# A change to a kernel

A Trainium2 kernel in raw Bass. Each change is traced through the code before it is run; then its result is given, and at the end why.

## The inputs

From the reference program:

~~~python
D_MODEL = 1024
BATCH = 1
SEQ = 256
DEPTH = 2
CONV_WIDTH = D_MODEL // 2
CONV_GROUPS = 8
CONV_K = 3
HEAD_DIM = 64
ATT_WIDTH = D_MODEL - CONV_WIDTH
ATT_HEADS = ATT_WIDTH // HEAD_DIM
IN_WIDTH = 3 * CONV_WIDTH + 3 * ATT_WIDTH
MOBA_BLOCK = 256
MOBA_TOPK = 3
QUERY_CHUNK = 32
ROPE_THETA = 10000.0
N_GROUPS = 4
EXPERTS_PER_GROUP = 4
N_EXPERTS = N_GROUPS * EXPERTS_PER_GROUP
TOP_K_IN_GROUP = 2
D_FF_EXPERT = D_MODEL // 4
EPS = 1e-6
NEG = -1e30
kernel_name = "hymba_conv_moba_hmoe_adaln"
_drawn_inputs = setup_inputs
def setup_inputs(seed: int = 0) -> dict:
    key = jax.random.key(seed)
    ks = jax.random.split(key, 24)
    f32 = jnp.float32
    D, L = D_MODEL, DEPTH
    def nrm(k, shape, s):
        return jax.random.normal(k, shape, f32) * s
    x = jax.random.normal(ks[0], (BATCH, SEQ, D), f32)
    c = jax.random.normal(ks[1], (BATCH, D), f32)
    offset = jax.random.randint(ks[2], (BATCH, 1), 0, 4096, dtype=jnp.int32)
    positions = offset + jnp.arange(SEQ, dtype=jnp.int32)[None, :]
    return {
        "x": x,
        "c": c,
        "positions": positions,
        "norm1_g": 1.0 + nrm(ks[3], (L, D), 0.02),
        "norm2_g": 1.0 + nrm(ks[4], (L, D), 0.02),
        "w_ada": nrm(ks[5], (L, D, 6 * D), 0.5 * D ** -0.5),
        "b_ada": nrm(ks[6], (L, 6 * D), 0.02),
        "w_in": nrm(ks[7], (L, D, IN_WIDTH), D ** -0.5),
        "conv_w": nrm(ks[8], (L, CONV_K, CONV_WIDTH), CONV_K ** -0.5),
        "q_norm_g": 1.0 + nrm(ks[9], (L, HEAD_DIM), 0.02),
        "k_norm_g": 1.0 + nrm(ks[10], (L, HEAD_DIM), 0.02),
        "conv_out_g": 1.0 + nrm(ks[11], (L, CONV_WIDTH), 0.02),
        "attn_out_g": 1.0 + nrm(ks[12], (L, ATT_WIDTH), 0.02),
        "w_out": nrm(ks[13], (L, D, D), D ** -0.5),
        "w_router_group": nrm(ks[14], (L, D, N_GROUPS), D ** -0.5),
        "b_router_group": nrm(ks[15], (L, N_GROUPS), 0.01),
        "w_router_expert": nrm(ks[16], (L, D, N_EXPERTS), D ** -0.5),
        "b_router_expert": nrm(ks[17], (L, N_EXPERTS), 0.01),
        "w_gate": nrm(ks[18], (L, N_EXPERTS, D, D_FF_EXPERT), D ** -0.5),
        "w_up": nrm(ks[19], (L, N_EXPERTS, D, D_FF_EXPERT), D ** -0.5),
        "w_down": nrm(ks[20], (L, N_EXPERTS, D_FF_EXPERT, D), D_FF_EXPERT ** -0.5),
    }
def setup_inputs(seed=0):
    import zlib
    import numpy as np
    out = dict(_drawn_inputs(seed))
    spreads = {}
    factors = {'norm1_g': 4.453,
     'norm2_g': 4.272,
     'q_norm_g': 8.0,
     'k_norm_g': 8.0,
     'conv_out_g': 6.026,
     'attn_out_g': 6.671,
     'b_router_group': 6.695,
     'b_router_expert': 8.0}
    for name, (base, spread) in spreads.items():
        noise = np.random.default_rng([zlib.crc32(name.encode()), seed]).standard_normal(out[name].shape)
        drawn = base * np.exp(spread * noise) if base else spread * noise
        out[name] = __import__('jax').numpy.asarray(drawn.astype(out[name].dtype))
    for name, factor in factors.items():
        out[name] = (out[name] * factor).astype(out[name].dtype)
    return out
~~~

## The kernel

This version passes the check below. Parts that the changes do not touch are left out, as marked.

~~~python
from contextlib import ExitStack
import concourse.bass as bass
import numpy as np
from concourse import mybir
ALU = mybir.AluOpType
ACT = mybir.ActivationFunctionType
AX = mybir.AxisListType
F32 = mybir.dt.float32
F32R = mybir.dt.float32r
I32 = mybir.dt.int32
P = 128
EPS = 1e-6
# ... lines 13 to 23 left out
PASSES = ((0, 0), (0, 1), (1, 0))
def trunk(nc, x, c, positions, norm1_g, norm2_g, w_ada, b_ada, w_in, conv_w, q_norm_g, k_norm_g,
          conv_out_g, attn_out_g, w_out, w_rg, b_rg, w_re, b_re, w_gate, w_up, w_down, out):
    _, S, D = x.shape
    L = norm1_g.shape[0]
    CW = conv_out_g.shape[1]
    AW = attn_out_g.shape[1]
    HD = q_norm_g.shape[1]
    H = AW // HD
    NE, _, F = w_gate.shape[1:]
    NG = w_rg.shape[2]
    EG = NE // NG
    NR = NG + NE
    T = S // P
    KD = D // P
# ... lines 39 to 52 left out
    IN_ORDER = (3, 4, 5, 0, 1, 2)
    with ExitStack() as ctx:
        def sb(name, shape, dt=F32):
            return ctx.enter_context(nc.sbuf_tensor(name, shape, dt))
        def sem(name):
            return ctx.enter_context(nc.semaphore(name))
        ps = ctx.enter_context(nc.psum_tensor("ps", [P, 8, 512], F32))
# ... lines 60 to 65 left out
        act_hi = sb("act_hi", [P, KD, S], F32R)
        act_lo = sb("act_lo", [P, KD, S], F32R)
        tokmaj = sb("tokmaj", [P, T, D])
        qkT = sb("qkT", [P, 2, H // 2, S])
        v_sb = sb("v_sb", [P, T, AW])
        cb = sb("cb", [P, KC, S])
        cc = sb("cc", [P, KC, S])
        cg = sb("cg", [P, KC, S + 2])
        work = sb("work", [P, 2, 4, 384])
        wflat = work[:, :, :, :].rearrange("p a b c -> p (a b c)")
        hf = wflat[:, 0:KD * S].rearrange("p (k s) -> p k s", k=KD)
        slots_i = wflat[:, 1024:1024 + P].bitcast(I32)
        ident = sb("ident", [P, P])
        ones = sb("ones", [P, P])
# ... lines 80 to 83 left out
        g_norm = sb("g_norm", [P, 2, L, KD])
        g_qk = sb("g_qk", [P, L, 2, HD])
        g_conv = sb("g_conv", [P, L, KC])
        g_attn = sb("g_attn", [P, L, KC])
        w_conv = sb("w_conv", [P, L, 3, KC])
        r_w = wflat[:, 0:L * KD * NR].rearrange("p (l k n) -> p l k n", l=L, k=KD)
        r_hi = sb("r_hi", [P, L, KD, NR], F32R)
        r_lo = sb("r_lo", [P, L, KD, NR], F32R)
        r_b = sb("r_b", [P, L, NR])
# ... lines 93 to 99 left out
        mod_b = sb("mod_b", [P, L, 6, KD])
        stat = sb("stat", [P, 64])
        rt = sb("rt", [P, 10, T, NR])
        rank = sb("rank", [P, NE])
        combine = sb("combine", [P, T, NE])
        sil = wflat[:, 0:2 * F].rearrange("p (b f) -> p b f", b=2)
        hid = wflat[:, 2 * F:4 * F].rearrange("p (b f) -> p b f", b=2)
# ... lines 107 to 112 stand in the diff
        before = sb("before", [P, P])
        slots = sb("slots", [P, P])
        slot_of = sb("slot_of", [P, T, NG])
        cw = sb("cw", [P, NE])
        over = sb("over", [P, NG])
        over_any = sb("over_any", [P, 2])
        over_i = sb("over_i", [P, L, 2], I32)
# ... lines 120 to 143 left out
        xT_done = sem("xT_done")
        hf_ready = sem("hf_ready")
        act_ready = sem("act_ready")
# ... lines 147 to 166 left out
        yatt_root = sem("yatt_root")
        yatt_ready = sem("yatt_ready")
        row_done = sem("row_done")
# ... lines 170 to 181 stand in the diff
        comb_ready = sem("comb_ready")
        cw_done = sem("cw_done")
        gather_done = sem("gather_done")
        hg_ready = sem("hg_ready")
        group_ready = sem("group_ready")
        y_ready = sem("y_ready")
        scatter_done = sem("scatter_done")
        scatter_used = sem("scatter_used")
# ... lines 190 to 211 left out
        dve_step = sem("dve_step")
        pool_step = sem("pool_step")
        def gu_unit(e, half):
# ... lines 215 to 220 stand in the diff
        for l in range(L):
            vectors += [(l, 2), (l, 3), (l, 4), (l, 5)] + ([(l + 1, 0), (l + 1, 1)] if l + 1 < L else [])
        place_of = {v: q for q, v in enumerate(vectors)}
        stream = [("a", j) for j in range(8)] + [("w", n) for n in range(RING)]
        quarters = 8
        for l in range(L):
            runs = [(2, 2), (2, 2), (2, 2), (2, 2), (4, 2), (4, 2)]
            if l + 1 < L:
# ... lines 229 to 236 left out
            if l + 1 < L:
# ... lines 238 to 250 left out
        NPAR = 9 + 4 * L
        @block.sync
        def _(sp):
            def weight(n):
                l, i = n // UL, n % UL
                raw_n = raw[:, slot_of_unit[("w", n)], :]
                if i < 12:
                    blk, half = IN_ORDER[i // 2], i % 2
                    return [(raw_n.rearrange("p (k n) -> p k n", k=4),
                             win_v[l, :, 4 * half:4 * half + 4, blk * 512:(blk + 1) * 512])]
# ... lines 261 to 264 left out
                for e in range(NE):
                    if i - 16 == down_unit(e):
                        return [(raw_n.rearrange("p (k n) -> p k n", k=2), down_v[l, e])]
                    for half in range(2):
                        if i - 16 == gu_unit(e, half):
                            dst = raw_n.rearrange("p (g k f) -> p g k f", g=2, k=4)
                            return [(dst[:, g, :, :], w[l, e, :, 4 * half:4 * half + 4, :])
                                    for g, w in enumerate((gate_v, up_v))]
# ... lines 273 to 311 left out
            sp.wait_ge(res_ready, L)
# ... lines 313 to 315 left out
        def _(pool):
            pool.memset(ident[:, :], 0.0).then_inc(pool_step, 1)
            pool.memset(mask[:, :], 0.0).then_inc(pool_step, 1)
            pool.memset(before[:, :], 0.0).then_inc(pool_step, 1)
# ... lines 320 to 338 left out
        def _(act):
            steps = [0]
            def link(ins):
                steps[0] += 1
                ins.then_inc(act_step, 1)
                act.wait_ge(act_step, steps[0])
# ... lines 345 to 366 left out
            def split(n):
                r = slot_of_unit[("w", n)]
                act.wait_ge(raw_full[r], landed[("w", n)])
                if n >= RING:
                    act.wait_ge(unit_used, n - RING + 1)
                act.activation(whi[:, n % RING, :], raw[:, r, :], ACT.Copy).then_inc(hi_done, 1)
# ... lines 373 to 375 left out
            def ada_out(v, b):
                q = place_of[v]
                act.wait_ge(acc_done, 2 * q + b + 1)
                if b == 0 and q > 0:
                    act.wait_ge(mod_used, q)
                act.activation(mod_rows[:, b * 512:(b + 1) * 512], ps[:, 6, :], ACT.Copy
                               ).then_inc(mod_evac, 1)
# ... lines 383 to 394 left out
            def norm_evac(m):
                act.wait_ge(mod_ready, m + 1)
                for bank in range(4):
                    act.wait_ge(xT_done, 4 * m + bank + 1)
# ... lines 399 to 402 left out
                    ins.then_inc(hf_ready, 1)
# ... lines 404 to 419 left out
            for l in range(L):
# ... lines 421 to 428 left out
                for w in range(2):
                    act.wait_ge(unit_used, n0 + 2 * w + 2)
                    bank = (4, 0)[w]
# ... lines 432 to 442 left out
                act.activation(v_sb[:, :, :], ps[:, 2:4, :], ACT.Copy).then_inc(proj_evac, 1)
# ... lines 444 to 451 left out
                ada_out((l, 3), 0)
                act.wait_ge(unit_used, n0 + 10)
                act.activation(cc[:, :, :], ps[:, 0:2, :].rearrange("p a (b s) -> p (a b) s", s=S),
                               ACT.Copy).then_inc(proj_evac, 1)
                ada_out((l, 3), 1)
                for w in range(2):
                    act.wait_ge(qkT_done, 2 * l + w + 1)
                    bank = (4, 0)[w]
                    act.activation(qkT[:, w, :, :],
                                   ps[:, bank:bank + 2, :].rearrange("p a (b s) -> p (a b) s", s=S),
                                   ACT.Copy).then_inc(qkT_ready, 1)
                    split(n0 + 12 + w)
                def exps(u):
                    act.wait_ge(max_ready, 4 * l + u + 1)
                    for h in (2 * u, 2 * u + 1):
                        for t in range(T):
                            cols = slice(0, P) if t == 0 else slice(P, 384)
                            ins = act.activation(work[:, h // 4, h % 4, cols], work[:, h // 4, h % 4, cols],
# ... lines 470 to 479 left out
                ada_out((l, 4), 0)
# ... lines 481 to 483 left out
                ada_out((l, 4), 1)
                split(n0 + 14)
                split(n0 + 15)
# ... lines 487 to 489 left out
                ada_out((l, 5), 0)
                exps(3)
                act.wait_ge(csum_done, l + 1)
                act.activation(cb[:, 0, :], ps[:, 4, 0:S], ACT.Sqrt, scale=1.0 / CW,
                               bias=eps_col).then_inc(croot, 1)
                pT_out(3)
                ada_out((l, 5), 1)
# ... lines 497 to 500 left out
                for j in range(KC):
                    ins = act.activation(hf[:, KC + j, :], ps[:, 4 + j // 2, (j % 2) * S:(j % 2 + 1) * S],
                                         ACT.Copy, scale=g_attn[:, l, j:j + 1])
                ins.then_inc(yf_ready, 1)
                if l + 1 < L:
                    ada_out((l + 1, 0), 0)
# ... lines 507 to 527 stand in the diff
                act.activation(rt[:, 8, :, 0:NG], rt[:, 8, :, 0:NG], ACT.Exp).then_inc(rexp_out, 1)
                act.wait_ge(rexp_in, 2 * l + 2)
                act.activation(stat[:, 36:38], stat[:, 36:38], ACT.Exp).then_inc(rexp_out, 1)
                split(n0 + 19)
                act.wait_ge(selT_done, l + 1)
                act.activation(selT, ps[:, 4:6, :].rearrange("p a (b s) -> p (a b) s", s=P)
                               .rearrange("p (g t) s -> p g t s", g=NG), ACT.Copy).then_inc(selT_ready, 1)
                split(n0 + 20)
# ... lines 536 to 553 left out
                with act.If(act.value_load(over_i[0:1, l, 0:1], min_val=0, max_val=1) > 0):
                    act.wait_ge(x_in, l + 1)
                    for k in range(KD):
                        act.activation(hg[:, k, :], ps[:, 6 + k // 4, (k % 4) * P:(k % 4 + 1) * P],
                                       ACT.Identity, scale=mod_t[:, 1, 1, k:k + 1],
                                       bias=mod_t[:, 1, 0, k:k + 1])
                    act.activation(selT[:, 0, :, :], ps[:, 1, 0:T * P].rearrange("p (t s) -> p t s", t=T),
# ... lines 561 to 572 left out
        def _(dve):
            steps = [0]
            def link(ins):
                steps[0] += 1
                ins.then_inc(dve_step, 1)
                dve.wait_ge(dve_step, steps[0])
# ... lines 579 to 583 left out
            def split(n):
                dve.wait_ge(hi_done, n + 1)
                dve.tensor_tensor(wlo[:, n % RING, :], raw[:, slot_of_unit[("w", n)], :],
                                  whi[:, n % RING, :].bitcast(F32), ALU.subtract).then_inc(lo_done, 1)
            def ahead(n):
                if n < NU:
                    split(n)
            def token_stat(m, t):
                dve.tensor_tensor_reduce(out=tokmaj[:, t, :], in0=res[:, t, :], in1=res[:, t, :],
                                         scale=1.0, scalar=0.0, op0=ALU.mult, op1=ALU.add,
# ... lines 594 to 616 left out
            link(dve.tensor_scalar(ang[:, 1, :, :], ang[:, 0, :, :], 1.0 / (2 * np.pi), TOP_MAGIC,
                                   ALU.mult, ALU.add))
            link(dve.tensor_scalar(ang[:, 2, :, :], ang[:, 1, :, :], -TOP_MAGIC, None, ALU.add))
            for part in (TWO_PI_A, TWO_PI_B, TWO_PI_C):
                link(dve.scalar_tensor_tensor(out=ang[:, 0, :, :], in0=ang[:, 2, :, :], scalar=-float(part),
                                              in1=ang[:, 0, :, :], op0=ALU.mult, op1=ALU.add))
            link(dve.tensor_scalar(ang[:, 1, :, :], ang[:, 0, :, :], float(np.pi / 2), None, ALU.add))
            link(dve.tensor_scalar(ang[:, 2, :, :], ang[:, 1, :, :], float(np.pi), None, ALU.is_gt))
            link(dve.scalar_tensor_tensor(out=ang[:, 1, :, :], in0=ang[:, 2, :, :], scalar=-float(2 * np.pi),
                                          in1=ang[:, 1, :, :], op0=ALU.mult, op1=ALU.add))
# ... lines 627 to 630 left out
            link(dve.tensor_tensor(r_lo[:, :, :, :], r_w[:, :, :, :], r_hi[:, :, :, :].bitcast(F32),
                                   ALU.subtract))
            dve.wait_ge(crep_ready, 4)
            def modulation(a):
                l, h = a // 2, a % 2
                dve.wait_ge(mod_used, place_of[(l, 3 * h + 1)] + 1)
                if a >= 2:
# ... lines 638 to 644 stand in the diff
                                         in1=g_norm[:, h, l, :], op0=ALU.add, op1=ALU.mult
                                         ).then_inc(mod_ready, 1)
            def gate_add(l, h):
                dve.wait_ge(mod_used, place_of[(l, 3 * h + 2)] + 1)
                dve.wait_ge(gate_bias, 32 * (l + 1))
                g2 = gates[:, h, :].rearrange("p (a b) -> p a b", a=2)
                dve.tensor_tensor(g2, g2, ps[:, 6:8, :], ALU.add).then_inc(gate_ready, 1)
            def activation_parts(m, banks):
                for bank in banks:
                    dve.wait_ge(hf_ready, 4 * m + bank + 1)
                    js = slice(2 * bank, 2 * bank + 2)
                    link(dve.tensor_copy(act_hi[:, js, :], hf[:, js, :]))
                    dve.tensor_tensor(act_lo[:, js, :], hf[:, js, :], act_hi[:, js, :].bitcast(F32),
                                      ALU.subtract).then_inc(act_ready, 1)
            def residual(l, t):
# ... lines 660 to 666 left out
                link(dve.tensor_tensor(res[:, t, :], res[:, t, :], tokmaj[:, t, :], ALU.add))
                token_stat(2 * l + 1, t)
            modulation(0)
            for l in range(L):
# ... lines 671 to 676 left out
                if l == 0:
                    split(0)
                activation_parts(2 * l, range(2, 4))
                if l == 0:
                    for n in range(1, RING):
                        split(n)
                for w in range(2):
                    for s in range(2):
                        for half in range(2):
                            hs = slice(half * HH, half * HH + HH)
# ... lines 687 to 690 left out
                split(n0 + 4)
                split(n0 + 5)
                split(n0 + 6)
                split(n0 + 7)
# ... lines 695 to 698 left out
                dve.tensor_reduce(stat[:, 4:36], wflat[:, 0:2048].rearrange("p (h d) -> p h d", d=HD),
                                  AX.X, ALU.add).then_inc(qk_sum, 1)
# ... lines 701 to 732 left out
                def softmax_max(u):
# ... lines 734 to 739 left out
                    for t in range(T):
                        cols = slice(0, P) if t == 0 else slice(P, 384)
# ... lines 742 to 761 left out
                for j in range(KC):
                    taps = [w_conv[:, l, k, j:j + 1] for k in range(3)]
                    link(dve.tensor_scalar(cc[:, j, :], cg[:, j, 0:S], taps[0], None, ALU.mult))
                    for k in (1, 2):
                        link(dve.scalar_tensor_tensor(out=cc[:, j, :], in0=cg[:, j, k:k + S], scalar=taps[k],
                                                      in1=cc[:, j, :], op0=ALU.mult, op1=ALU.add))
# ... lines 768 to 770 left out
                split(n0 + 14)
                split(n0 + 15)
# ... lines 773 to 781 left out
                link(dve.tensor_copy(act_hi[:, 0:KC, :], cc[:, :, :]))
                dve.tensor_tensor(act_lo[:, 0:KC, :], cc[:, :, :], act_hi[:, 0:KC, :].bitcast(F32),
                                  ALU.subtract).then_inc(ymc_ready, 1)
# ... lines 785 to 787 left out
                for t in range(T):
                    ins = dve.tensor_tensor_reduce(out=tokmaj[:, t, AW:2 * AW], in0=tokmaj[:, t, 0:AW],
                                                   in1=tokmaj[:, t, 0:AW], scale=1.0, scalar=0.0,
                                                   op0=ALU.mult, op1=ALU.add, accum_out=stat[:, t:t + 1])
# ... lines 792 to 800 left out
                link(dve.tensor_copy(act_hi[:, KC:KD, :], hf[:, KC:KD, :]))
                dve.tensor_tensor(act_lo[:, KC:KD, :], hf[:, KC:KD, :], act_hi[:, KC:KD, :].bitcast(F32),
                                  ALU.subtract).then_inc(yma_ready, 1)
                dve.wait_ge(gate_ready, 2 * l + 1)
                for t in range(T):
# ... lines 806 to 815 stand in the diff
                def wide(ap, n):
                    return ap.unsqueeze(2).to_broadcast([P, T, n])
                def first_max(values, n, top, onehot):
# ... lines 819 to 824 left out
                glog = lg[:, :, 0:NG]
                goh_c = rt[:, 6, :, 0:NG]
                goh, oh1, oh2, em = (rt[:, i, :, 0:n] for i, n in ((1, NG), (2, NE), (3, NE), (4, NE)))
                first_max(glog, NG, col(52), goh)
                dve.tensor_copy(goh_c, goh).then_inc(oh_ready, 1)
                dve.tensor_tensor(rt[:, 8, :, 0:NG], glog, wide(col(52), NG), ALU.subtract
                                  ).then_inc(rexp_in, 1)
                link(dve.tensor_scalar(slot_of[:, :, :], goh, -BIG, BIG, ALU.mult, ALU.add))
                dve.wait_ge(place_done, l + 1)
                link(dve.tensor_tensor(slot_of[:, :, :], slot_of[:, :, :],
                                       ps[:, 3, 0:T * NG].rearrange("p (t g) -> p t g", t=T), ALU.add))
                for g in range(NG):
# ... lines 837 to 847 stand in the diff
                dve.tensor_copy(over_i[:, l, :], over_any[:, :]).then_inc(over_known, 1)
                link(dve.tensor_scalar(rt[:, 5, :, 0:NG], goh, -1.0, -NEG, ALU.add, ALU.mult))
                for t in range(T):
                    e4 = [rt[:, i, t, 0:NE].rearrange("p (g e) -> p g e", e=EG) for i in (4,)][0]
                    link(dve.tensor_tensor(e4, rt[:, 0, t, NG:NR].rearrange("p (g e) -> p g e", e=EG),
                                           rt[:, 1, t, 0:NG].unsqueeze(2).to_broadcast([P, NG, EG]),
                                           ALU.mult))
                    link(dve.tensor_tensor(e4, e4, rt[:, 5, t, 0:NG].unsqueeze(2)
                                           .to_broadcast([P, NG, EG]), ALU.add))
                first_max(em, NE, col(54), oh1)
                link(dve.scalar_tensor_tensor(out=em, in0=oh1, scalar=10 * NEG, in1=em, op0=ALU.mult,
                                              op1=ALU.add))
# ... lines 860 to 872 stand in the diff
                        dve.wait_ge(scatter_done, T * (NG * l + g))
                    dve.tensor_tensor(y_sb.rearrange("p (a b) -> p a b", a=2), ps[:, 4:6, :],
                                      gates[:, 1, :].rearrange("p (a b) -> p a b", a=2), ALU.mult
                                      ).then_inc(y_ready, 1)
# ... lines 877 to 884 stand in the diff
                dve.wait_ge(rexp_out, 2 * l + 2)
                link(dve.tensor_scalar(col(60), stat[:, 36:38], 1.0, None, ALU.add))
                link(dve.tensor_tensor(col(60), col(60), col(58), ALU.mult))
                link(dve.reciprocal(col(60), col(60)))
                link(dve.tensor_tensor(stat[:, 38:40], stat[:, 36:38], col(60), ALU.mult))
                link(dve.tensor_tensor(oh1, oh1, wide(col(60), NE), ALU.mult))
# ... lines 891 to 899 stand in the diff
                    g = e // EG
                    dve.wait_ge(sil_done, E + 1)
                    if e >= 2:
# ... lines 903 to 912 left out
                    dve.tensor_tensor(hidT_lo[:, e % 2, :, :], ps[:, 2, 0:2 * P].rearrange("p (k s) -> p k s", k=2),
                                      hidT_hi[:, e % 2, :, :].bitcast(F32), ALU.subtract).then_inc(hidT_ready, 1)
# ... lines 915 to 923 left out
                with dve.If(dve.value_load(over_i[0:1, l, 0:1], min_val=0, max_val=1) > 0):
                    dve.wait_ge(scatter_used, T * NG * (l + 1))
                    dve.wait_ge(selT_ready, l + 1)
                    for t in range(T):
                        x_link(dve.tensor_tensor(rt[:, 7, t, 0:NG], slot_of[:, t, :], over[:, :], ALU.mult))
                    x_link(dve.tensor_scalar(rt[:, 9, 0, 0:NG], over[:, :], -BIG, BIG, ALU.mult, ALU.add))
                    for t in range(T):
                        x_link(dve.tensor_tensor(rt[:, 7, t, 0:NG], rt[:, 7, t, 0:NG], rt[:, 9, 0, 0:NG], ALU.add))
                    x_link(dve.tensor_reduce(over_any[:, 0:T], rt[:, 7, :, 0:NG], AX.X, ALU.min))
                    for t in range(T):
                        x_link(dve.tensor_scalar(sel[:, 0, t, :], slots[:, :], over_any[:, t:t + 1], -float(P),
                                               ALU.subtract, ALU.is_equal))
                        x_link(dve.tensor_tensor(rt[:, 9, t, 0:NE].rearrange("p (e g) -> p e g", g=NG),
                                               combine[:, t, :].rearrange("p (g e) -> p e g", g=NG),
                                               over[:, :].unsqueeze(1).to_broadcast([P, EG, NG]), ALU.mult))
                        ins = dve.tensor_reduce(rt[:, 7, t, 0:EG],
                                                rt[:, 9, t, 0:NE].rearrange("p (e g) -> p e g", g=NG),
                                                AX.X, ALU.add)
# ... lines 942 to 951 left out
                    dve.tensor_tensor(y_sb.rearrange("p (a b) -> p a b", a=2), ps[:, 4:6, :],
                                      gates[:, 1, :].rearrange("p (a b) -> p a b", a=2), ALU.mult
                                      ).then_inc(x_y, 1)
                    for t in range(T):
                        dve.wait_ge(x_back, T * l + t + 1)
                        row = res[:, t, :].rearrange("p (a b) -> p a b", a=2)
                        dve.tensor_tensor(row, row, ps[:, 6:8, :], ALU.add).then_inc(x_added, 1)
# ... lines 959 to 967 left out
        def _(pe):
# ... lines 969 to 972 left out
            def ada_acc(v, b):
                q = place_of[v]
                if q > 0 or b > 0:
                    pe.wait_ge(mod_evac, 2 * q + b)
                if b == 0 and q > 0 and vectors[q - 1][1] % 3 == 2:
                    pe.wait_ge(gate_ready, 2 * vectors[q - 1][0] + vectors[q - 1][1] // 3 + 1)
                for k in range(KD):
                    unit = ("a", 4 * q + 2 * b + k // 4)
                    if k % 4 == 0:
                        pe.wait_ge(raw_full[slot_of_unit[unit]], landed[unit])
                    w = raw[:, slot_of_unit[unit], (k % 4) * 512:(k % 4 + 1) * 512]
                    ins = pe.matmul(ps[32 * (k % 4):32 * (k % 4) + 32, 6, :], c_rep[:, k, :], w,
                                    start=(k < 4), stop=(k >= 4), skip_group_check=True)
                    if k == 3:
                        ins.then_inc(ada_used, 1)
                ins.then_inc(acc_done, 1)
            def ada_sum(v):
                q = place_of[v]
                kind = v[1] % 3
                pe.wait_ge(mod_evac, 2 * q + 2)
                if kind < 2:
                    for j in range(KD):
                        ins = pe.matmul(ps[:, 7, kind * KD + j:kind * KD + j + 1], mod_rows[:, j::KD],
                                        rowsel[:, 0:1], start=True, stop=True)
                else:
                    pe.wait_ge(mod_ready, 2 * v[0] + v[1] // 3 + 1)
                    for n in range(2):
                        ins = pe.matmul(ps[:, 6 + n, :], rowsel[:, :], mod_rows[:, n * 512:(n + 1) * 512],
                                        start=True, stop=True)
                ins.then_inc(mod_used, 1)
            def transposes(m):
                for t in range(T):
                    pe.wait_ge(xn_ready, T * m + t + 1)
                    for bank in range(4):
# ... lines 1007 to 1009 left out
                        if t == T - 1:
                            ins.then_inc(xT_done, 1)
            acts = (act_hi, act_lo)
# ... lines 1013 to 1022 left out
            for l in range(L):
# ... lines 1024 to 1026 left out
                for i in range(3):
                    bank = (4, 0, 2)[i]
                    for half in range(2):
                        w = wait_unit(n0 + 2 * i + half)
                        pe.wait_ge(act_ready, 4 * 2 * l + (4 if i else 2 * half + 2))
# ... lines 1032 to 1042 left out
                def conv_block(i, bank):
                    for half in range(2):
                        w = wait_unit(n0 + 6 + 2 * i + half)
# ... lines 1046 to 1054 left out
                def qk_transposes(w):
                    bank = (4, 0)[w]
# ... lines 1057 to 1079 left out
                def scores(u):
                    for h, bank, _ in heads(u):
                        rows = slice((h % 2) * HD, (h % 2) * HD + HD)
                        for t in range(T):
                            cols = slice(0, P) if t == 0 else slice(P, 384)
# ... lines 1085 to 1094 left out
                def values(u):
                    pe.wait_ge(pT_ready, 4 * l + u + 1)
                    for h, bank, p in heads(u):
# ... lines 1098 to 1100 left out
                        pe.matmul(ps[:, bank, y1], p[:, P:2 * P], v_sb[:, 0, vs], start=True, stop=False)
                        ins = pe.matmul(ps[:, bank, y1], p[:, 2 * P:3 * P], v_sb[:, 1, vs], start=False,
# ... lines 1103 to 1107 left out
                ada_acc((l, 4), 0)
# ... lines 1109 to 1112 left out
                ada_acc((l, 4), 1)
# ... lines 1114 to 1118 left out
                ada_sum((l, 4))
                ada_acc((l, 5), 0)
# ... lines 1121 to 1123 left out
                for j in range(KC):
                    ins = pe.matmul(ps[:, 4, 0:S], ones[:, :], cb[:, j, :], start=(j == 0), stop=(j == KC - 1))
                ins.then_inc(csum_done, 1)
                probs_T(3)
                ada_acc((l, 5), 1)
                values(3)
                ada_sum((l, 5))
                def out_proj(s, t):
                    for half in range(2):
                        w = wait_unit(n0 + 12 + 2 * s + half)
                        for kk in range(2):
                            k = 4 * s + 2 * half + kk
                            for p, (pa, pw) in enumerate(PASSES):
                                for n in range(2):
                                    c0 = kk * D + n * 512
                                    ins = pe.matmul(ps[:, 2 * t + n, :], acts[pa][:, k, t * P:(t + 1) * P],
                                                    w[pw][:, c0:c0 + 512], start=(k == 0 and p == 0),
# ... lines 1141 to 1149 left out
                for j in range(KC):
                    for t in range(T):
                        a0 = (j % 2) * S + t * P
                        ins = pe.transpose(ps[:, 4 + j // 2, a0:a0 + P], tokmaj[:, t, j:AW:KC], ident[:, :])
                ins.then_inc(yT_done, 1)
# ... lines 1155 to 1218 stand in the diff
                    cols = slice((g % 2) * P, (g % 2 + 1) * P)
                    for kk in range(4):
                        k = 4 * half + kk
                        for p, (pa, pw) in enumerate(PASSES):
                            ins = pe.matmul(
                                ps[:, e % 2, :], acts[pa][:, k, cols],
                                w[pw].rearrange("p (g k f) -> p g k f", g=2, k=4)[:, :, kk, :],
                                start=(k == 0 and p == 0), stop=(k == KD - 1 and p == 2))
                    return ins
                def hid_transpose(e):
# ... lines 1229 to 1232 left out
                    for kk in range(2):
                        ins = pe.transpose(ps[:, 2, kk * P:(kk + 1) * P], hid[:, e % 2, kk::2], ident[:, :])
                    ins.then_inc(hidT_done, 1)
                def down(e):
# ... lines 1237 to 1245 left out
                    for kk in range(2):
                        for p, (pa, pw) in enumerate(PASSES):
                            for n in range(2):
                                c0 = kk * D + n * 512
                                ins = pe.matmul(ps[:, 4 + n, :], hT[pa][:, e % 2, kk, :],
# ... lines 1251 to 1258 stand in the diff
                        ins = pe.transpose(ps[:, 4 + i // 4, (i % 4) * P:(i % 4 + 1) * P], sel[:, g, t, :],
                                           ident[:, :])
                ins.then_inc(selT_done, 1)
# ... lines 1262 to 1284 left out
                with pe.If(pe.value_load(over_i[0:1, l, 0:1], min_val=0, max_val=1) > 0):
                    pe.wait_ge(x_sel, l + 1)
                    pe.wait_ge(scatter_used, T * NG * (l + 1))
# ... lines 1288 to 1291 left out
                    for t in range(T):
                        pe.transpose(ps[:, 1, t * P:(t + 1) * P], sel[:, 0, t, :], ident[:, :])
# ... lines 1294 to 1299 left out
                    for i in range(EG):
# ... lines 1301 to 1303 left out
                        for half in range(2):
                            pe.wait_ge(x_full, loads + 32 * (half + 1))
                            w = stage.rearrange("p (g k f) -> p g k f", g=2, k=4)
                            for kk in range(4):
                                k = 4 * half + kk
                                ins = pe.matmul(ps[:, 0, :], hg[:, k, :], w[:, :, kk, :], start=(k == 0),
# ... lines 1310 to 1354 left out
~~~

## The check

Each version is built for the chip and then run in the instruction-level simulator with its race detector on. The run must end, and the outputs must be finite and agree with the reference within bounds. A version can fail by a data race, a semaphore race, a deadlock, NaN or inf, wrong values, a read of memory that it has not written, or a refusal by the build. The simulator fills memory that was never written with NaN and refuses most reads of bytes that still belong to an earlier tile.

## Change 1, to the kernel above

~~~diff
--- before.py
+++ after.py
@@ -107,6 +107,7 @@
         sel = wflat[:, 1024:1024 + NG * T * P].rearrange("p (g t s) -> p g t s", g=NG, t=T)
         selT = cb[:, :, :].rearrange("p k s -> p (k s)").rearrange("p (g t s) -> p g t s", g=NG, t=T)
         hg = cc[:, :, :].rearrange("p k s -> p (k s)").rearrange("p (k s) -> p k s", k=KD)
+        logitT = v_sb[0:NR, 0, 0:S]
         y_sb = v_sb[:, :, :].rearrange("p t d -> p (t d)")
         hidT_hi = sb("hidT_hi", [P, 2, 2, P], F32R)
         hidT_lo = sb("hidT_lo", [P, 2, 2, P], F32R)
@@ -170,12 +171,15 @@
         yT_done = sem("yT_done")
         yf_ready = sem("yf_ready")
         yma_ready = sem("yma_ready")
+        logitT_done = sem("logitT_done")
+        logitT_ready = sem("logitT_ready")
         logit_done = sem("logit_done")
         rexp_in = sem("rexp_in")
         rexp_out = sem("rexp_out")
         rw_ready = sem("rw_ready")
         oh_ready = sem("oh_ready")
         place_done = sem("place_done")
+        count_done = sem("count_done")
         sel_ready = sem("sel_ready")
         selT_done = sem("selT_done")
         selT_ready = sem("selT_ready")
@@ -215,6 +219,8 @@
             return half if e == 0 else 3 * e - 1 + half
         def down_unit(e):
             return 3 * e + 4 if e < NE - 1 else 3 * NE - 1
+        def spread_bank(g, t):
+            return 0 if g == NG - 1 and t == T - 1 else 6
         X_LOADS = 16 * 5 * EG
         two_dma = {gu_unit(e, half) for e in range(NE) for half in range(2)}
         vectors = [(0, 0), (0, 1)]
@@ -507,21 +513,24 @@
                     ada_out((l + 1, 0), 1)
                 m = 2 * l + 1
                 norm_root(m)
+                if l + 1 < L:
+                    ada_out((l + 1, 1), 0)
                 norm_evac(m)
+                if l + 1 < L:
+                    ada_out((l + 1, 1), 1)
                 split(n0 + 16)
-                if l + 1 < L:
-                    for b in range(2):
-                        ada_out((l + 1, 1), b)
                 split(n0 + 17)
                 def group_in(g):
-                    act.wait_ge(gather_done, NG * l + g + 1)
                     if g > 0:
-                        act.wait_ge(group_ready, NG * l + g)
+                        act.wait_ge(group_ready, 2 * (NG * l + g))
                     for k in range(KD):
+                        if k % 4 == 0:
+                            act.wait_ge(gather_done, 2 * (NG * l + g) + k // 4 + 1)
                         ins = act.activation(hg[:, k, :], ps[:, 6 + k // 4, (k % 4) * P:(k % 4 + 1) * P],
                                              ACT.Identity, scale=mod_t[:, 1, 1, k:k + 1],
                                              bias=mod_t[:, 1, 0, k:k + 1])
-                    ins.then_inc(hg_ready, 1)
+                        if k % 4 == 3:
+                            ins.then_inc(hg_ready, 1)
                 group_in(0)
                 split(n0 + 18)
                 act.wait_ge(rexp_in, 2 * l + 1)
@@ -638,7 +647,7 @@
                     if h == 0:
                         dve.wait_ge(hf_ready, 4 * (a - 1))
                     else:
-                        dve.wait_ge(hg_ready, NG * l)
+                        dve.wait_ge(hg_ready, 2 * NG * l)
                 link(dve.tensor_tensor(mod_t[:, h, :, :], ps[:, 7, 0:2 * KD].rearrange("p (v k) -> p v k", v=2),
                                        mod_b[:, l, 3 * h:3 * h + 2, :], ALU.add))
                 dve.scalar_tensor_tensor(out=mod_t[:, h, 1, :], in0=mod_t[:, h, 1, :], scalar=1.0,
@@ -806,10 +815,11 @@
                     residual(l, t)
                 token_scale(2 * l + 1)
                 activation_parts(2 * l + 1, range(4))
-                split(n0 + 16)
+                dve.wait_ge(logitT_done, l + 1)
+                dve.tensor_copy(logitT, ps[0:NR, 0, 0:S]).then_inc(logitT_ready, 1)
                 dve.wait_ge(logit_done, l + 1)
                 lg = rt[:, 0, :, :]
-                link(dve.tensor_tensor(lg, ps[:, 0, 0:T * NR].rearrange("p (t n) -> p t n", t=T),
+                link(dve.tensor_tensor(lg, ps[:, 0, S:S + T * NR].rearrange("p (t n) -> p t n", t=T),
                                        r_b[:, l, :].unsqueeze(1).to_broadcast([P, T, NR]), ALU.add))
                 def col(i):
                     return stat[:, i:i + T]
@@ -837,11 +847,12 @@
                     for t in range(T):
                         ins = dve.tensor_scalar(sel[:, g, t, :], slots[:, :], slot_of[:, t, g:g + 1], None,
                                                 ALU.is_equal)
-                ins.then_inc(sel_ready, 1)
+                    ins.then_inc(sel_ready, 1)
                 if l + 1 < L:
                     modulation(2 * l + 2)
-                split(n0 + 17)
-                link(dve.tensor_scalar(over[:, :], ps[:, 3, T * NG:(T + 1) * NG], float(P), None, ALU.is_gt))
+                split(n0 + 16)
+                dve.wait_ge(count_done, l + 1)
+                link(dve.tensor_scalar(over[:, :], ps[:, 2, 0:NG], float(P), None, ALU.is_gt))
                 dve.tensor_reduce(over_any[:, 0:1], over[:, :], AX.X, ALU.max)
                 link(dve.tensor_tensor(rt[:, 7, 0, 0:NG], over[:, :], slots[:, 0:NG], ALU.mult))
                 link(dve.tensor_reduce(over_any[:, 1:2], rt[:, 7, 0, 0:NG], AX.X, ALU.add))
@@ -860,13 +871,15 @@
                 first_max(em, NE, col(56), oh2)
                 dve.tensor_tensor(stat[:, 36:38], col(56), col(54), ALU.subtract).then_inc(rexp_in, 1)
                 def group_parts(g):
-                    dve.wait_ge(hg_ready, NG * l + g + 1)
                     if g >= 2:
                         dve.wait_ge(unit_used, n0 + 16 + gu_unit(EG * (g - 1) - 1, 1) + 1)
-                    half = slice((g % 2) * P, (g % 2 + 1) * P)
-                    link(dve.tensor_copy(act_hi[:, :, half], hg))
-                    dve.tensor_tensor(act_lo[:, :, half], hg, act_hi[:, :, half].bitcast(F32),
-                                      ALU.subtract).then_inc(group_ready, 1)
+                    cols = slice((g % 2) * P, (g % 2 + 1) * P)
+                    for half in range(2):
+                        dve.wait_ge(hg_ready, 2 * (NG * l + g) + half + 1)
+                        ks = slice(4 * half, 4 * half + 4)
+                        link(dve.tensor_copy(act_hi[:, ks, cols], hg[:, ks, :]))
+                        dve.tensor_tensor(act_lo[:, ks, cols], hg[:, ks, :], act_hi[:, ks, cols].bitcast(F32),
+                                          ALU.subtract).then_inc(group_ready, 1)
                 def group_out(g):
                     dve.wait_ge(unit_used, n0 + 16 + down_unit(EG * g + EG - 1) + 1)
                     if g > 0:
@@ -877,8 +890,10 @@
                 def spread_in(g, t):
                     dve.wait_ge(scatter_done, T * (NG * l + g) + t + 1)
                     row = res[:, t, :].rearrange("p (a b) -> p a b", a=2)
-                    dve.tensor_tensor(row, row, ps[:, 6:8, :], ALU.add).then_inc(scatter_used, 1)
+                    bank = spread_bank(g, t)
+                    dve.tensor_tensor(row, row, ps[:, bank:bank + 2, :], ALU.add).then_inc(scatter_used, 1)
                 group_parts(0)
+                split(n0 + 17)
                 split(n0 + 18)
                 dve.wait_ge(rexp_out, 2 * l + 1)
                 link(dve.tensor_reduce(col(58), rt[:, 8, :, 0:NG], AX.X, ALU.add))
@@ -891,9 +906,9 @@
                 link(dve.tensor_tensor(oh2, oh2, wide(stat[:, 38:40], NE), ALU.mult))
                 dve.tensor_tensor(combine[:, :, :], oh1, oh2, ALU.add).then_inc(comb_ready, 1)
                 split(n0 + 19)
+                split(n0 + 20)
                 dve.wait_ge(cw_done, l + 1)
                 link(dve.tensor_copy(cw[:, :], ps[:, 3, 16:16 + NE]))
-                split(n0 + 20)
                 dve.wait_ge(gate_ready, 2 * l + 2)
                 for e in range(NE):
                     E = l * NE + e
@@ -1155,64 +1170,73 @@
                 if l + 1 < L:
                     ada_acc((l + 1, 0), 0)
                     ada_acc((l + 1, 0), 1)
+                    ada_sum((l + 1, 0))
                 pe.wait_ge(yma_ready, l + 1)
                 for t in range(T):
                     ins = out_proj(1, t)
                     if t < T - 1:
                         ins.then_inc(row_done, 1)
                 if l + 1 < L:
-                    ada_sum((l + 1, 0))
+                    ada_acc((l + 1, 1), 0)
                 transposes(2 * l + 1)
                 if l + 1 < L:
-                    ada_acc((l + 1, 1), 0)
-                pe.wait_ge(act_ready, 4 * (2 * l + 2))
+                    ada_acc((l + 1, 1), 1)
                 rw = (r_hi, r_lo)
-                for t in range(T):
-                    for k in range(KD):
-                        for p, (pa, pw) in enumerate(PASSES):
-                            ins = pe.matmul(ps[:, 0, t * NR:(t + 1) * NR], acts[pa][:, k, t * P:(t + 1) * P],
-                                            rw[pw][:, l, k, :], start=(k == 0 and p == 0),
-                                            stop=(k == KD - 1 and p == 2))
+                pe.wait_ge(xT_done, 4 * (2 * l + 2))
+                pe.wait_ge(hf_ready, 4 * (2 * l + 1) + 1)
+                for k in range(KD):
+                    if k % 2 == 0:
+                        pe.wait_ge(act_ready, 4 * (2 * l + 1) + k // 2 + 1)
+                    for p, (pa, pw) in enumerate(PASSES):
+                        ins = pe.matmul(ps[0:NR, 0, 0:S], rw[pw][:, l, k, :], acts[pa][:, k, :],
+                                        start=(k == 0 and p == 0), stop=(k == KD - 1 and p == 2))
+                ins.then_inc(logitT_done, 1)
+                pe.wait_ge(logitT_ready, l + 1)
+                for t in range(T):
+                    ins = pe.transpose(ps[:, 0, S + t * NR:S + (t + 1) * NR], logitT[:, t * P:(t + 1) * P],
+                                       ident[0:NR, 0:NR])
                 ins.then_inc(logit_done, 1)
-                if l + 1 < L:
-                    ada_acc((l + 1, 1), 1)
-                    ada_sum((l + 1, 1))
                 pe.wait_ge(oh_ready, l + 1)
                 goh = rt[:, 6, :, 0:NG]
-                pe.matmul(ps[:, 3, 0:NG], before[:, :], goh[:, 0, :], start=True, stop=True)
-                pe.matmul(ps[:, 3, NG:2 * NG], before[:, :], goh[:, 1, :], start=True, stop=False)
-                pe.matmul(ps[:, 3, NG:2 * NG], ones[:, :], goh[:, 0, :], start=False, stop=True)
-                for t in range(T):
-                    ins = pe.matmul(ps[:, 3, 2 * NG:3 * NG], ones[:, :], goh[:, t, :], start=(t == 0),
+                pe.matmul(ps[:, 3, 0:T * NG], before[:, :], goh, start=True, stop=False, skip_group_check=True)
+                pe.matmul(ps[:, 3, NG:2 * NG], ones[:, :], goh[:, 0, :], start=False, stop=True,
+                          skip_group_check=True).then_inc(place_done, 1)
+                for t in range(T):
+                    ins = pe.matmul(ps[:, 2, 0:NG], ones[:, :], goh[:, t, :], start=(t == 0),
                                     stop=(t == T - 1))
-                ins.then_inc(place_done, 1)
+                ins.then_inc(count_done, 1)
+                if l + 1 < L:
+                    ada_sum((l + 1, 1))
                 def gather(g):
                     if g == 0 and l + 1 < L:
                         pe.wait_ge(mod_ready, 2 * l + 3)
                     if g > 0:
                         pe.wait_ge(scatter_used, T * (NG * l + g - 1))
-                        pe.wait_ge(hg_ready, NG * l + g)
+                        pe.wait_ge(hg_ready, 2 * (NG * l + g))
                     for k in range(KD):
                         for t in range(T):
                             ins = pe.matmul(ps[:, 6 + k // 4, (k % 4) * P:(k % 4 + 1) * P],
                                             tokmaj[:, t, k::KD], sel[:, g, t, :],
                                             start=(t == 0), stop=(t == T - 1))
-                    ins.then_inc(gather_done, 1)
+                        if k % 4 == 3:
+                            ins.then_inc(gather_done, 1)
                 def scatter(g, t):
                     pe.wait_ge(y_ready, NG * l + g + 1)
                     if g < NG - 1:
-                        pe.wait_ge(hg_ready, NG * l + g + 1)
-                    if t > 0:
+                        pe.wait_ge(hg_ready, 2 * (NG * l + g + 1))
+                    bank = spread_bank(g, t)
+                    if t > 0 and bank == 6:
                         pe.wait_ge(scatter_used, T * (NG * l + g) + t)
                     for n in range(2):
-                        ins = pe.matmul(ps[:, 6 + n, :], selT[:, g, t, :], y_sb[:, n * 512:(n + 1) * 512],
+                        ins = pe.matmul(ps[:, bank + n, :], selT[:, g, t, :], y_sb[:, n * 512:(n + 1) * 512],
                                         start=True, stop=True)
                     ins.then_inc(scatter_done, 1)
                 def gate_up(e, half):
                     E = l * NE + e
                     g = e // EG
+                    if e % EG == 0:
+                        pe.wait_ge(group_ready, 2 * (NG * l + g) + half + 1)
                     if half == 0:
-                        pe.wait_ge(group_ready, NG * l + g + 1)
                         if e >= 2:
                             pe.wait_ge(hid_ready, E - 1)
                     w = wait_unit(n0 + 16 + gu_unit(e, half))
@@ -1251,8 +1275,9 @@
                                                 w[pw][:, c0:c0 + 512], start=(i == 0 and kk == 0 and p == 0),
                                                 stop=(i == EG - 1 and kk == 1 and p == 2))
                     ins.then_inc(unit_used, 1)
-                pe.wait_ge(sel_ready, l + 1)
+                pe.wait_ge(sel_ready, NG * l + 1)
                 gather(0)
+                pe.wait_ge(sel_ready, NG * (l + 1))
                 for g in range(NG):
                     for t in range(T):
                         i = T * g + t
~~~

### Trace

1. The hunks, in the diff's order:
 - `logitT` is a new alias `v_sb[0:NR, 0, 0:S]`.
 - New semaphores: `logitT_done`, `logitT_ready`, `count_done`.
 - `spread_bank` gives bank 0 for (g=3, t=1), else 6.
 - ACT: `ada_out((l+1,1),b)` moves around `norm_evac`. `group_in` waits and signals per half.
 - DVE: the `hg_ready` constant doubles. `logitT` is copied and logits are read at column S. `sel_ready` counts per group. The count is read from bank 2. `group_parts` is halved, `spread_in` takes a bank, and splits 16, 17 and 20 move.
 - PE: ada calls move, logits are computed transposed, the place matmuls merge, the count goes to bank 2, and gather, scatter and gate_up waits change.

2. `logitT`: who else uses these bytes? NR = 4+16 = 20, S = 256, and a `v_sb` row has 512, so the slice fits. In each layer its earlier readers are PE's `values(0)` and `values(1)`. DVE writes after `dve.wait_ge(logitT_done, l + 1)`, which PE signals much later in program order; the Trainium skill says matmuls complete in order. `y_sb`, the other alias, is written in `group_out`, after DVE has waited on `logit_done`, so PE's transposes have read `logitT`. Layer 1's ACT write of `v_sb` waits on later `unit_used`. Closed.

3. Transposed logits in bank 0. The stationary operand is `rw[pw][:, l, k, :]`, [128,20]; moving is `acts[pa][:, k, :]`, [128,256]; the output is [20,256]. Both operands are F32R as before, and the output is 1 KiB, half a bank. Does the write meet ACT still evacuating bank 0? `pe.wait_ge(hf_ready, 4 * (2 * l + 1) + 1)` is 5 for l=0, met by the first increment of m=1, bank 0. The `act_ready` waits run 5, 6, 7, 8 at k=0, 2, 4, 6; `activation_parts` signals bank b after k=2b and 2b+1. The last value equals the removed wait `4*(2l+2)`=8, so banks 1 to 3 are also evacuated afterwards.

4. Transposes back: input [20,128], identity `ident[0:NR, 0:NR]`, output [128,20] at columns 256 and 276; the end is 296 of 512. PE waits on `logitT_ready`, so DVE has finished reading bank 0. The start flag clears bits but not data, and nothing accumulates onto the old half. DVE reads `S:S + T * NR`, the same columns, after `logit_done`. All 20 input rows were copied. Bank 0 is next written by `gate_up(0, 0)`, after `group_ready`, later in DVE order than the read. Closed.

5. Place: `ps[:, 3, 0:T * NG]` takes `goh` [128,2,4], eight columns; a 3-D moving operand into a flat output is also the shape of `gate_up`. Start marks columns 0:8 written; the second matmul adds ones·goh0 to columns 4:8. Column group 0 is before·goh0 and group 1 is before·goh1 + ones·goh0, as before. Is the open group on columns 0:4 a fault? The check is skipped and the skill page on PSUM permits a synchronised read. The count goes to bank 2 columns 0:4, so DVE reading bank 3 after `place_done` does not collide. `over` waits on `count_done`. Bank 2 is next written by `hid_transpose`, whose hidden input DVE supplies after that read.

6. Ada order, l=0. `ada_sum((1,0))` needs both ACT evacuations, which stand on ACT before `norm_root(m)`, while PE has not yet reached its `yma_ready` wait. Then come out_proj, `ada_acc((1,1),0)`, transposes. ACT: norm_root, `ada_out(..,0)`, norm_evac, `ada_out(..,1)`. Can they interlock? `ada_out(..,0)` waits on `mod_used` q, met by `ada_sum((1,0))`, and on acc_done, given before transposes. PE's second half waits on mod_evac 2q+1, given before norm_evac. norm_evac needs transposes, already issued. No cycle. Bank 7's earlier gate contents are protected by the `gate_ready` wait in `ada_acc` of (1,0).

7. `modulation(2l+2)` waits for `ada_sum((l+1,1))`, which PE issues after the count and before gather. DVE reaches modulation after `oh_ready` and the sel loop; PE needs neither sel nor a later DVE split for it. The raw-slot stream, which decides when these ada weights land relative to w16, is left out. The first runs, 16 quarters and 12 units, suggest quarters precede units, but this is not proved.

8. Splits. `split(n0+16)` on ACT needs unit_used of the out projection, already issued. DVE's 16 precedes `group_parts(0)`; 17 now follows it. ACT's 17 needs no DVE 17, and then feeds `group_in(0)`, so no cycle among the printed waits. DVE's 20 before `cw_done`: ACT's 20 wants gate_up(0,1), which needs lo 17 and `group_ready`, both earlier. The cw matmul needs `comb_ready`, also earlier. The order of PE's calls there is left out, but none of those inputs needs `split(n0+20)`.

9. Halved groups, l=0: gather(0) signals 1 after k=3 and 2 after k=7; `group_in(0)` waits 1 at k=0 and 2 at k=4; hg_ready goes 1, 2; `group_parts(0)` waits 1, 2; group_ready goes 1, 2. g=1 waits group_ready 2, hg_ready 2. g=3 waits gather_done 7, 8. ACT reading bank 6 while PE fills bank 7 is not a collision. `gate_up(4, 0)` waits 3 and `(4, 1)` waits 4; later experts of the group follow in queue order. `modulation(3)` waits hg_ready 8 = 2·4·1. `sel_ready` 1 covers gather(0) and 4 the rest.

10. `scatter(3, 1)` writes banks 0 and 1 without `scatter_used`. Could gate_up readers still be there? `y_ready` 4 follows the last down, which follows every hidden tile and hence the reads of banks 0 and 1. `spread_in` reads `bank:bank + 2` after scatter_done 8. The next writers are the overflow branch, which waits `scatter_used` 8, and layer 1's transposes, which wait on `xn_ready`; the scale that signals it stands later in DVE order, so it follows this DVE read. Closed.

11. No printed line yields a fault. The riskiest new access is `scatter(3, 1)` into banks 0 and 1, closed by `pe.wait_ge(y_ready, NG * l + g + 1)`. The unseen stream order leaves some deadlock risk. The forecast is a pass.

Verdict before the run: it passes the check (chance of passing: 79 in 100).

### Result

The version passed the check.

## Why change 1 passed

A near version failed with a data race:

~~~text
PsumBankConflict: PSUM bank conflict (core 0): DVE READ(ps) and the earlier PE WRITE(ps) both use PSUM bank 3, partitions 0-31, and nothing orders them: the earlier instruction is PE instruction #854 and engine DVE is only synchronized with PE instructions through #852.
Prior Instruction I-4044 :  PE Matmult out=[dt.float32@ps_set+1544:[[4096, 128], [1, 4]]] in=[dt.float32@rt_set+260:[[400, 128], [1, 4]], dt.float32@ones_set:[[128, 128], [1, 128]]] start_tensor_calc=False stop_tensor_calc=True tile_size=(128, 128) tile_position=(0, 0)  update:S[count_done]++1
[cut]
~~~

From that version to this one:

~~~diff
--- before.py
+++ after.py
@@ -853,5 +853,5 @@
                 split(n0 + 16)
                 dve.wait_ge(count_done, l + 1)
-                link(dve.tensor_scalar(over[:, :], ps[:, 3, T * NG:(T + 1) * NG], float(P), None, ALU.is_gt))
+                link(dve.tensor_scalar(over[:, :], ps[:, 2, 0:NG], float(P), None, ALU.is_gt))
                 dve.tensor_reduce(over_any[:, 0:1], over[:, :], AX.X, ALU.max)
                 link(dve.tensor_tensor(rt[:, 7, 0, 0:NG], over[:, :], slots[:, 0:NG], ALU.mult))
@@ -1203,5 +1203,5 @@
                           skip_group_check=True).then_inc(place_done, 1)
                 for t in range(T):
-                    ins = pe.matmul(ps[:, 3, 2 * NG:3 * NG], ones[:, :], goh[:, t, :], start=(t == 0),
+                    ins = pe.matmul(ps[:, 2, 0:NG], ones[:, :], goh[:, t, :], start=(t == 0),
                                     stop=(t == T - 1))
                 ins.then_inc(count_done, 1)
~~~

The easiest place to break was PSUM bank 3. PE signals `place_done` on the second place matmul, then issues the two count matmuls (T = 2). DVE leaves `dve.wait_ge(place_done, l + 1)` and reads `ps[:, 3, 0:T * NG]` for `slot_of` while those may still be writing.

This version writes the count to `ps[:, 2, 0:NG]`, so the overlap falls in different banks. DVE reads bank 2 only after `dve.wait_ge(count_done, l + 1)`.

The near version wrote `ps[:, 3, 2 * NG:3 * NG]`. Its message names the matmul that updates `count_done`, at offset 1544 = 3 × 512 + 8: bank 3, columns 8 to 11. It is PE #854 and DVE was synchronized through #852, which fits the place matmul followed by two count matmuls. The part of the message shown does not print the DVE instruction; the only printed DVE read of bank 3 between the waits on `place_done` and `count_done` is the `slot_of` addition.

The rule is in the message and in the Trainium skill's PSUM page: two engines must be ordered per bank and 32-partition quadrant, even at disjoint columns. The kernel before the change used bank 3 for both, but put `place_done` on the last count matmul, so the DVE read followed all writes.

Earlier uses of bank 2 are ordered by `pe.wait_ge(oh_ready, l + 1)`: DVE signals it after its residual reads and after `activation_parts` has waited on `hf_ready` for ACT's evacuation of the transposes.

The trace in hindsight. Step 5 decided it: the count in bank 2 lets DVE read bank 3 after `place_done`, and the count read has `count_done`.

Step 8 says "ACT's 20 wants gate_up(0,1)". RING is left out. The printed DVE splits, `range(1, RING)` followed by `split(n0 + 4)`, suggest RING = 4; then the wait is n0 + 17, met by unit 16, `gate_up(0, 0)`. The words are likely false, but the order still holds, since `gate_up(0, 0)` comes earlier.

The other numbers recount correctly. Step 7's quarter and unit counts rest on a guess about left-out lines, as does step 5's claim that DVE supplies the hidden tile. The pass settles the stream-order deadlock doubt for this run; a chip run is not run.

To carry over. When a semaphore increment moves to an earlier matmul of a sequence, check whether the later matmuls still write the PSUM bank that the released engine reads, counting by bank and quadrant and not by column.
